# A change to a kernel

A Trainium2 kernel in raw Bass. Each change is traced through the code before it is run; then its result is given, and at the end why.

## The inputs

From the reference program:

~~~python
D_MODEL = 1024
BATCH = 1
SEQ = 512
DEPTH = 2
GRID_W = 64
CTX_LEN = 256
EPS = 1e-6
POOL_WINDOWS = (2, 4, 8, 16)
POOL_GROUPS = len(POOL_WINDOWS)
POOL_GROUP_DIM = D_MODEL // 8
POOL_WIDTH = POOL_GROUPS * POOL_GROUP_DIM
SGU_HEADS = 4
SGU_HEAD_DIM = D_MODEL // 8
SGU_WIDTH = SGU_HEADS * SGU_HEAD_DIM
CHUNK = 128
AB_IN = 2 * POOL_WIDTH + 3 * SGU_WIDTH
AB_MIX = POOL_WIDTH + SGU_WIDTH
FNET_HEADS = 4
FNET_HEAD_DIM = D_MODEL // 8
FNET_WIDTH = FNET_HEADS * FNET_HEAD_DIM
MLA_HEADS = 8
QK_NOPE = 64
QK_ROPE = 32
V_DIM = 64
Q_LORA = D_MODEL // 4
KV_LORA = D_MODEL // 8
MLA_WIDTH = MLA_HEADS * V_DIM
CD_IN = 2 * FNET_WIDTH + Q_LORA + KV_LORA + QK_ROPE + MLA_WIDTH
CD_MIX = FNET_WIDTH + MLA_WIDTH
ROPE_AXIS = QK_ROPE // 2
ROPE_BASE = 10000.0
Q_BLOCK = 128
ALPHA = (2 * DEPTH) ** 0.25
BETA = (8 * DEPTH) ** -0.25
N_EVEN = (DEPTH + 1) // 2
N_ODD = DEPTH // 2
CHUNK_2 = 64
HEAD_DIM = 64
N_HEADS_TOTAL = D_MODEL // HEAD_DIM
N_HEADS_B = N_HEADS_TOTAL // 4
def setup_inputs(seed=0):
    out = dict(first_inputs(seed))
    for name, value in second_inputs(seed + 1).items():
        if name != "x":
            out[name + "_2"] = value
    return out
def setup_inputs(seed=0):
    import zlib
    import numpy as np
    out = dict(_drawn_inputs(seed))
    spreads = {}
    factors = {'ctx': 8.0,
     'c_ctx': 5.279,
     'ab_b_mod': 8.0,
     'ab_pool_scale': 8.0,
     'ab_sgu_b': 8.0,
     'cd_b_mod': 8.0,
     'cd_q_norm': 8.0,
     'cd_kv_norm': 8.0,
     'cd_w_q_up': 6.632,
     'diff_lambda_k1_2': 8.0,
     'rel_bias_2': 2.681}
    for name, (base, spread) in spreads.items():
        noise = np.random.default_rng([zlib.crc32(name.encode()), seed]).standard_normal(out[name].shape)
        drawn = base * np.exp(spread * noise) if base else spread * noise
        out[name] = __import__('jax').numpy.asarray(drawn.astype(out[name].dtype))
    for name, factor in factors.items():
        out[name] = (out[name] * factor).astype(out[name].dtype)
    return out
~~~

## The kernel

This version passes the check below. Parts that the changes do not touch are left out, as marked.

~~~python
from contextlib import ExitStack
import math
import numpy as np
import concourse.bass as bass
from concourse import mybir
F32 = mybir.dt.float32
F32R = mybir.dt.float32r
ACT = mybir.ActivationFunctionType
ALU = mybir.AluOpType
AX = mybir.AxisListType
P = 128
D = 1024
KT = D // P
# ... lines 14 to 16 left out
NT = L // P
NC = LC // P
BANK = 512
EPS = 1e-6
DEPTH = 2
ALPHA = (2 * DEPTH) ** 0.25
# ... lines 23 to 29 left out
NEG = -1e30
CAP = 44.0
CW = 256
# ... lines 33 to 47 left out
ROPE_AT, ZERO_AT = (2, 0, 3, 1), (None, 1, 2, 0)
CD_PIECES = {n: divmod(i, 4) for i, n in enumerate((4, 6, 7, 8, 10, 12, 14, 15, 21, 22, 23, 24, 26, 27, 28, 30))}
LATE_MOD = [("ab_w_mod", c0) for c0 in range(2 * D, 3 * D, CW)] + [("cd_w_mod", c0) for c0 in range(0, 3 * D, CW)]
TAIL = 4
FAST_FROM = 2
FAST_ORDER = ((1, "A11", "a"), (6, "S2", "b"), (5, "S1", "c"), (7, "S3", "b"), (2, "A12", "a"), (3, "S4", "c"), (4, "A22", "b"))
FAST_PLACE = {"A11": 0, "A12": 1, "A22": 2, "S1": 3, "S2": 4, "S3": 5, "S4": 6}
# ... lines 55 to 60 stand in the diff
for _t in range(6):
    AB_STEPS += [("v", 7, _t), ("vn", _t), ("mod", 10 + _t)]
AB_STEPS.append(("end", 7))
MOD_BEHIND = {(1, 0, 0): (16,), (1, 0, 1): (17,), (1, 1, 0): (18, 19), (2, 0, 0): (20,), (2, 1, 0): (21,), (3, 0, 0): (22,), (3, 1, 0): (23,)}
for _i, _ch in enumerate((1, 2, 3, 4, 5, 8, 9)):
    if _ch == 9:
        AB_STEPS.append(("split_out",))
# ... lines 68 to 82 left out
    def mark(self, event):
        self.count += self.step
        self.values[event] = self.count
        return self.sem, self.step
# ... lines 87 to 145 left out
    for letter, both in (("a", "band_pair"), ("d", "diff_quad")):
        single = streams[letter]
        streams[letter] = [step for i in range(0, len(single), 2) for step in [(both, *single[i][1:]), *single[i:i + 2]]]
    for letter, both, items in (("c", "band_value_pair", bands), ("g", "diff_value_pair", diffs)):
# ... lines 150 to 191 left out
    assert all(next(rest, None) is None for rest in at.values())
# ... lines 193 to 198 left out
def build(nc, A, out):
# ... lines 200 to 204 left out
    with ctx:
# ... lines 206 to 221 left out
        stored = signal("stored", 16)
        psum_full = signal("psum_full")
# ... lines 224 to 226 left out
        cd_kept, squared, f_cs_made = signal("cd_kept"), signal("squared"), signal("f_cs_made")
# ... lines 228 to 239 left out
        biased, residual, kept_dve = signal("variance_biased"), signal("residual_step"), signal("latent_kept_by_dve")
# ... lines 241 to 247 left out
        pool_biased = signal("mean_biased_by_pool")
        consts_set, zeroed, pooled = signal("consts_set"), signal("pool_in_zeroed"), signal("pooled")
        rsqrt_made, ln_made, masked = (signal(n) for n in ("rsqrt_made", "ln_made", "band_masked"))
        bank_of, freed = {}, {}
        psum = ctx.enter_context(nc.psum_tensor("psum", [P, 8 * BANK], F32))
        def bank(b, n=BANK, off=0):
            return psum[:, b * BANK + off:b * BANK + off + n]
        def full(event, n=BANK, off=0):
            return bank(bank_of.get(event, 0), n, off)
        def rows(event, p0, p1, n=BANK, off=0):
# ... lines 258 to 264 left out
        X = sb(ctx, "X", [P, NT, D])
# ... lines 266 to 277 left out
        half = sb(ctx, "minus_half", [P, 8])
# ... lines 279 to 282 left out
        stats = sb(ctx, "stats", [P, 32])
# ... lines 284 to 290 left out
        wide = [sb(ctx, "wide", [P, D]) for _ in range(2)]
        post_g, pre_g = sb(ctx, "post_g", [P, D]), sb(ctx, "pre_g", [P, D])
# ... lines 293 to 450 left out
        def weights(key):
            nk, n = shape_of(CHUNK[key])
# ... lines 453 to 464 left out
        def stat(kind, i, a, b):
            t, width, base, n = {"rms": (stats, 3, 0, 4), "turn": (stats, 3, 12, 4), "v": (stats_first, 9, 0, 24),
                                 "ln": (stats_first, 16, 0, 10), "latent": (stats_first, 2, 160, 10), "mla": (stats_first, 4, 180, 16),
                                 "band": (stats_mix, 3, 0, 24), "diff": (stats_mix, 7, 72, 16), "ob": (stats_mix, 8, 184, 4)}[kind]
            return t[:, base + width * (i % n) + a:base + width * (i % n) + b]
# ... lines 470 to 515 left out
        def sync_program(sp):
            loaded = [0]
            def raws_to(end):
                while loaded[0] < min(end + 1, len(PLAN)):
                    c = loaded[0]
                    name, layer, kind, c0, n, _ = PLAN[c]
                    nk, width = shape_of(c)
# ... lines 523 to 533 left out
                    if c > 1:
                        before = key_of[c - 2]
                        if before[0] == "mod":
                            sp.wait_ge(*psum_full["modp", before[1]])
                        else:
                            sp.wait_ge(*w_lo_made[before])
# ... lines 540 to 548 left out
            sp.dma_start(cols[:, :], A["l_columns"]).then_inc(*cols_landed.mark("all"))
            sp.dma_start(ident[:, :], A["k_ident"]).then_inc(*ident_landed.mark("all"))
            for p in range(4):
                for n in (p, p + 4):
                    sp.dma_start(mod_w[n][:, :, :], mod_chunk("ab_w_mod", n * CW)).then_inc(*mod_landed[n].mark(n))
                sp.dma_start(X[:, p, :], A["l_x_turned"][p]).then_inc(*x_landed[p].mark("turned"))
# ... lines 555 to 557 left out
            def plain_tokens():
                sp.wait_ge(*scaled_act["xs", 3, 0])
                sp.wait_ge(*part_made["sum", ("xs", 3, 1)])
                for t in range(NT):
                    sp.dma_start(X[:, t, :], A["x"][0, t * P:(t + 1) * P, :]).then_inc(*x_landed[t].mark("all"))
                sp.wait_ge(*scaled_act["xt", NT + 1, 0])
                sp.wait_ge(*part_made["sum", ("xt", NT + 1, 1)])
                sp.dma_start(CTX[:, :, :], A["ctx"][0].rearrange("(t p) d -> p t d", p=P)).then_inc(*ctx_landed.mark("all"))
            def late(m):
                s = m % 3 if m < 12 else 0
                before = m - 1 if m > 12 else m - 3
                sp.wait_ge(*psum_full["modp", 8 + before if m > 2 else 7])
# ... lines 570 to 577 left out
            sp.dma_start(sgu_wT[:, :, :], A["l_sgu_turned"]).then_inc(*sgu_w_landed.mark("all"))
            sp.dma_start(pool_w[:, :, :], A["ab_pool_w"][0].rearrange("g c d -> c g d")).then_inc(*pool_w_landed.mark("all"))
            sp.dma_start(sgu_b[:, :, :], A["ab_sgu_b"][0].partition_broadcast(P)).then_inc(*sgu_b_landed.mark("all"))
# ... lines 581 to 608 left out
            sp.dma_start(dft_d[:, :], A["k_dft_d"]).then_inc(*dft_d_landed.mark("all"))
            sp.dma_start(dft_l[:, :, :, :, :], A["k_dft_l"].rearrange("(t p) r s l -> p t r s l", p=P)).then_inc(*dft_l_landed.mark("all"))
            q_heads = A["cd_w_q_up"][0].rearrange("(k p) (h c) -> k p h c", p=P, c=QK)
            kv_heads = A["cd_w_kv_up"][0].rearrange("p (h c) -> p h c", c=P)
            sp.wait_ge(*swap_zeroed["all"])
# ... lines 614 to 626 left out
            sp.dma_start(v_up[:, :].rearrange("p (h c) -> p h c", c=64), kv_heads[:, :, NOPE:P]).then_inc(*mla_landed.mark("all"))
# ... lines 628 to 632 left out
            def gains(s, layer):
                g = A["mix_post_g_2"] if s[0] == "mix" else A[f"ffn{s[1]}_post_g_2"]
                sp.dma_start(post_g[:, :], g[layer].partition_broadcast(P)).then_inc(*post_g_landed.mark(s))
                if s[0] == "mix":
                    sp.wait_ge(*psum_full["bv", s, 4 * NT - 1])
                if s != ("ffn", 2, DEPTH - 1):
                    after = A["mix_pre_g_2"][layer] if s[0:2] == ("ffn", 1) else A["ffn2_pre_g_2"][layer]
                    if s[0:2] == ("ffn", 2):
                        after = A["ffn1_pre_g_2"][layer + 1]
                    sp.dma_start(pre_g[:, :], after.partition_broadcast(P)).then_inc(*pre_g_landed.mark(s))
            before = None
            for layer in range(DEPTH):
                for s in (("ffn", 1, layer), ("mix", layer), ("ffn", 2, layer)):
                    begin = CHUNK["mix_in", layer, 0] if s[0] == "mix" else CHUNK["gate", s[1], layer, 0]
                    if s[0] == "ffn":
                        raws_to(begin + 4)
                        sp.wait_ge(*residual["scaled", before or "cd", NT - 1])
                        gains(s, layer)
                    if s[0] == "mix":
                        raws_to(begin + 3)
                        sp.wait_ge(*psum_full["y", before, NT - 1])
# ... lines 654 to 656 left out
                        sp.wait_ge(*residual["normed", before, NT - 1])
                        sp.dma_start(dist, A["k_distance"]).then_inc(*dist_landed.mark(layer))
                        raws_to(begin + 4)
                        sp.dma_start(sub_g[:, :], A["diff_subln_g_2"][layer].partition_broadcast(P)).then_inc(*lam_landed.mark(layer))
                        for i, name in enumerate(("q1", "k1", "q2", "k2")):
                            sp.dma_start(lam[:, i, :], A[f"diff_lambda_{name}_2"][layer].partition_broadcast(P)).then_inc(*lam_landed.mark(layer))
                        raws_to(CHUNK[s, 3])
                        sp.wait_ge(*weighed["sum", s, 4 * NT - 1])
# ... lines 665 to 673 stand in the diff
            rot = Ring(range(8))
            def claim(b, event):
                if b in holder:
                    pe.wait_ge(*freed.get(holder[b], (psum_full.sem, 1)))
                holder[b] = event
                bank_of[event] = b
                return b
            def done(m, event):
                m.then_inc(*psum_full.mark(event))
# ... lines 683 to 693 left out
            def project(event, w, j, n, hi, lo, off, width, ring):
                b = claim(ring.take(), event)
                for k in range(KT):
                    m = mm3(psum[0:n, b * BANK:b * BANK + width], w[0][:, k, j:j + n], w[1][:, k, j:j + n],
                            tokens(hi, k, off, width), tokens(lo, k, off, width), k == 0, k == KT - 1)
                done(m, event)
            def project_tokens(event, w, n, hi, lo, t, ring):
                b = claim(ring.take(), event)
                for k in range(KT):
                    m = mm3(bank(b, n), tokens(hi, k, t * P, P), tokens(lo, k, t * P, P), w[0][:, k, :], w[1][:, k, :],
                            k == 0, k == KT - 1)
                done(m, event)
            def mod_product(n, w, b=None):
                event = ("modp", n)
                b = claim(rot.take() if b is None else b, event)
                for k in range(KT):
                    p0 = 32 * (k % 4)
                    m = mm(psum[p0:p0 + 32, b * BANK:b * BANK + CW], silu_c[:, k, :], w[:, k, :], k < 4, k > KT - 5)
                done(m, event)
            def mod_turn(n, b=None):
# ... lines 714 to 716 left out
                for j in range(2):
                    m = pe.transpose(bank(b, P, P * j), mod_row[mod_turn_of(n) % 2][:, j * P:(j + 1) * P], ident[:, :])
                done(m, event)
            def turn(kind, t, src, banks=None):
                for h in range(2):
                    b = claim(banks[h] if banks else rot.take(), (kind, t, h))
                    for k in range(4):
                        m = pe.transpose(bank(b, P, k * P), src[:, (4 * h + k) * P:(4 * h + k + 1) * P], ident[:, :])
                    done(m, (kind, t, h))
            def gate_row(event):
                b = claim(rot.take(), event)
                pe.wait_ge(*diag_made[event])
                done(mm(bank(b), ones[:, :], work_tile(event)[:, :], True, True), event)
            def rms_turn(s, t):
                for h in range(2):
                    b = claim(2 * t + h, ("rt", s, t, h))
                    if h == 0:
                        pe.wait_ge(*residual["scaled", s, t])
                    for j in range(4):
                        k = 4 * h + j
                        m = pe.transpose(bank(b, P, j * P), wide[1][:, k * P:(k + 1) * P], ident[:, :])
                    done(m, ("rt", s, t, h))
            def down_part(s, nk, hi, lo, c, i, off, ready, opens, halves=(0, 1)):
                w = weights((s, c))
                for h in halves:
                    b = 2 * i + h
                    if opens:
                        claim(b, ("y", s, i, h))
                    for kk in range(2):
                        k = 2 * c + kk
                        ready(i, k, h)
                        m = mm3(bank(b), tokens(hi, k, off, P), tokens(lo, k, off, P), w[0][:, kk, h * BANK:(h + 1) * BANK],
                                w[1][:, kk, h * BANK:(h + 1) * BANK], opens and kk == 0, False)
                return m
            def down(s, nk, hi, lo, ready, follow):
                chunks = nk // 2
                last = [chunks - TAIL + c for c in range(TAIL)]
                for c in range(chunks - TAIL):
                    begin((s, c))
                    for i in range(NT):
                        m = down_part(s, nk, hi, lo, c, i, i * P, ready, c == 0)
# ... lines 758 to 763 stand in the diff
                            pe.wait_ge(*w_lo_made[s, c])
                        m = down_part(s, nk, hi, lo, c, i, i * P, ready, chunks == TAIL and n == 0)
                        if s == "cd" and i == n == 0:
                            attn_turns()
                        if n == TAIL - 1:
                            done(m, ("y", s, i))
                        elif i == NT - 1:
# ... lines 771 to 776 left out
            def keep_busy(n):
                for _ in range(n):
                    mm(bank(7, P), ones[:, :], ones[:, :], True, True)
# ... lines 780 to 812 left out
            pe.wait_ge(*ident_landed["all"])
# ... lines 814 to 905 left out
            pe.wait_ge(*pool_w_landed["all"])
# ... lines 907 to 914 left out
            pe.wait_ge(*sgu_w_landed["all"])
# ... lines 916 to 1006 left out
            pe.wait_ge(*mla_landed["all"])
# ... lines 1008 to 1014 left out
            pe.wait_ge(*dft_d_landed["all"])
            pe.wait_ge(*dft_l_landed["all"])
# ... lines 1017 to 1136 left out
            def ffn(f, layer, before, more):
# ... lines 1138 to 1147 left out
                for q, key in enumerate(fast_keys(f, layer)):
                    banks = {}
                    for product, name, to in FAST_ORDER:
# ... lines 1151 to 1155 left out
                        elif product == 6:
                            pe.wait_ge(*w_lo_made[key, "S2"])
                            if q == 0:
                                pe.wait_ge(*fast_t["lo", s])
# ... lines 1160 to 1174 left out
                def ready(i, k, h):
# ... lines 1176 to 1338 left out
            before = "cd"
            for layer in range(DEPTH):
# ... lines 1341 to 1343 left out
                before = ("ffn", 2, layer)
        def scalar_program(act):
# ... lines 1346 to 1356 left out
            def split_hi(key):
                c = CHUNK[key]
                nk, n = shape_of(c)
# ... lines 1360 to 1364 left out
                act.activation(split_tiles(key)[0][:, 0:nk * n], raw[c % 2][:, 0:nk * n], ACT.Copy).then_inc(*w_hi_made.mark(key))
# ... lines 1366 to 1383 left out
            for name in ("c", "c_ctx"):
                if name == "c":
                    act.wait_ge(*cols_landed["all"])
                    act.wait_ge(*silu_zeroed["all"])
# ... lines 1388 to 1394 left out
            def turn(kind, t, hi, off, scale, shift):
# ... lines 1396 to 1400 left out
                for k in range(4):
                    m = act.activation(wv[:, k, :], src[:, k, :], ACT.Identity, scale=scale[:, k:k + 1], bias=shift[:, k:k + 1])
# ... lines 1403 to 1407 left out
                act.activation(tokens(hi, slice(0, 4), off, P), wv, ACT.Copy).then_inc(*h_hi_made.mark(event))
# ... lines 1409 to 1411 left out
                act.activation(tokens(hi, slice(4, 8), off, P), wv, ACT.Copy).then_inc(*h_hi_made.mark(event))
            def split_hi_of(event, o, src, ready):
                act.wait_ge(*ready)
                act.activation(o, src, ACT.Copy).then_inc(*h_hi_made.mark(event))
            def gate_copy(event, s, h):
                copy(gate_rows[:, s, h * BANK:(h + 1) * BANK], event, full(event), gate_row_made)
            def normalize(s, t, tile):
                act.wait_ge(*residual["ln_bias", s, t])
                i = {"ab_x": 0, "ab_c": 4, "cd": 6}[s] + t
                act.activation(tile, tile, ACT.Identity, scale=stat("ln", i, 14, 15), bias=stat("ln", i, 15, 16)).then_inc(*normed.mark((s, t)))
            def turn_square(s, t):
                act.wait_ge(*(ln_put[t] if s == "cd" else residual["x", s, t]))
                if t:
                    act.wait_ge(*psum_full["rt", s, t - 1, 1])
                act.activation(wide[1][:, :], X[:, t, :], ACT.Square, scale=D ** -0.5,
                               accum_out=stat("turn", t, 0, 1)).then_inc(*squared.mark(("turn", s, t)))
            def turn_hi(s, t):
                for h in range(2):
                    event = ("rt", s, t, h)
# ... lines 1431 to 1438 stand in the diff
                act.activation(wide[0][:, :], psum[:, 2 * t * BANK:(2 * t + 2) * BANK], ACT.Square, scale=D ** -0.5,
                               accum_out=stat("rms", t, 0, 1)).then_inc(*squared.mark(event))
            def down(s, nk, sink, more=True, split_ff=None):
                first_chunk, chunks = CHUNK[s, 0], nk // 2
                for c in range(chunks - TAIL):
                    if c:
                        split_at(first_chunk + c + 1)
# ... lines 1446 to 1466 left out
            def features(p):
# ... lines 1468 to 1472 left out
                act.activation(w[:, :], x_turned[:, k, :], ACT.Identity, scale=scale1[:, k, 0:1], bias=mod_ab[:, k, 0:1]).then_inc(*scaled_act.mark(event))
# ... lines 1474 to 1489 left out
            for step in AB_STEPS:
# ... lines 1491 to 1502 left out
                elif kind in ("group", "made"):
# ... lines 1504 to 1506 left out
                    if ch < 2:
                        if ch == j == r == 0:
                            act.wait_ge(*zeroed["all"])
# ... lines 1510 to 1536 left out
            for ch in range(8):
# ... lines 1538 to 1541 left out
                if ch == 5:
                    for t in range(6):
                        w = work_tile(("latents", t))
                        act.wait_ge(*work_free(("latents", t)))
                        if t < NT:
                            event = ("q", t)
                            act.wait_ge(*psum_full[event])
                            act.activation(w[:, 0:LATENT_Q], full(event, 256), ACT.Square, accum_out=stat("latent", t, 0, 1)).then_inc(*squared.mark(event))
                        event = ("kv", t)
                        act.wait_ge(*psum_full[event])
                        act.activation(w[:, LATENT_Q:LATENT_Q + P], full(event, P, LATENT_Q), ACT.Square,
                                       accum_out=stat("latent", NT + t, 0, 1)).then_inc(*squared.mark(event))
# ... lines 1554 to 1614 left out
            for n in range(len(seq) + 2):
                if n in CD_PIECES:
                    split_piece(*CD_PIECES[n])
                if n < len(seq):
# ... lines 1619 to 1623 left out
                    act.activation(probs[n % 2][:, :], psum[:, b * BANK:b * BANK + LA], ACT.Exp, bias=stat("mla", n, 1, 2), scale=SC,
                                   accum_out=stat("mla", n, 2, 3)).then_inc(*exp_made.mark(("mla", hd, t)))
# ... lines 1626 to 1653 left out
            def ffn(f, layer, before, more):
                s = ("ffn", f, layer)
                used = []
                def gate(k, half_, n):
# ... lines 1658 to 1661 left out
                    elif before == "cd":
                        act.wait_ge(*residual[max((e for e in work_order if work_number[e] % 3 == u), key=work_number.get)])
# ... lines 1664 to 1678 left out
                def keep(q, product, to, name):
                    act.wait_ge(*psum_full["fast", s, q, product])
                    b = bank_of.get(("fast", s, q, to), 0)
                    act.activation(fast_stage(q, name), bank(b, quarter), ACT.Copy).then_inc(*fast_kept.mark((s, q, name)))
# ... lines 1683 to 1735 left out
            def mixing(layer, before):
                s = ("mix", layer)
                def put(c0, half_, off, n):
                    dst, scale = feature[c0]
# ... lines 1740 to 1748 left out
                for step in MIX_ORDER["act"]:
# ... lines 1750 to 1765 left out
                    elif kind == "band_scores":
# ... lines 1767 to 1769 left out
                        act.activation(w, w, ACT.Exp, bias=stat("band", i, 0, 1), scale=-1.0, accum_out=stat("band", i, 1, 2)).then_inc(*exp_made.mark(("a", s, i)))
# ... lines 1771 to 1776 left out
                    elif kind == "diff_scores":
                        _, i, h, t = step
                        for mp in range(2):
                            w = (map1 if mp else map0)[i % 2][:, 0:(t + 1) * P]
                            act.wait_ge(*maxed["b", s, i, mp])
                            act.activation(w, w, ACT.Exp, bias=stat("diff", i, mp, mp + 1), scale=-1.0, accum_out=stat("diff", i, 2 + mp, 3 + mp)).then_inc(
# ... lines 1783 to 1845 left out
        def vector_program(dve):
            def split_lo(key):
                c = CHUNK[key]
                nk, n = shape_of(c)
                hi, lo = split_tiles(key)
# ... lines 1851 to 1856 left out
            def split_first(key, rest):
                c, at = CHUNK[key], slice(2 * CW, KT * CW) if rest else slice(0, 2 * CW)
                hi, lo = split_tiles(key)
# ... lines 1860 to 1862 left out
            def split_columns(key, j):
                c = CHUNK[key]
                hi, lo, whole = (t[:, 0:KT * CW].rearrange("p (k n) -> p k n", k=KT)[:, :, j * P:(j + 1) * P] for t in (*split_tiles(key), raw[c % 2]))
                dve.wait_ge(*w_hi_made[key])
                dve.tensor_tensor(lo, whole, hi.bitcast(F32), ALU.subtract).then_inc(*w_lo_made.mark(key if j else (key, "first")))
            def split_piece(c, i):
                key = ("cd", c)
                hi, lo = split_tiles(key)
# ... lines 1871 to 1874 left out
            def split_lo_of(event, o, src, hi):
                dve.wait_ge(*h_hi_made[event])
                dve.tensor_tensor(o, src, hi.bitcast(F32), ALU.subtract).then_inc(*h_lo_made.mark(event))
            def bias_variance(event, a, scale, weight=1.0):
                dve.tensor_scalar(a, a, scale / weight ** 2, EPS / weight ** 2, ALU.mult, ALU.add).then_inc(*biased.mark(event))
            dve.memset(silu_c[:, :, :], 0.0).then_inc(*silu_zeroed.mark("all"))
            def mod_turn(n):
                dst, name, ch = mods(n)
                event = ("modt", n)
                if n == 0:
                    dve.wait_ge(*cols_landed["all"])
# ... lines 1886 to 1914 left out
            def layer_norm(s, t, tile, grow, g_row):
# ... lines 1916 to 1918 left out
                else:
                    dve.wait_ge(*(x_landed[t] if s == "ab_x" else ctx_landed)["all"])
# ... lines 1921 to 1926 left out
                for h in range(2):
                    w, sl = work_tile(("lnw", s, t, h)), slice(h * BANK, (h + 1) * BANK)
                    dve.wait_ge(*work_free(("lnw", s, t, h)))
                    dve.tensor_tensor(w[:, :], y[:, sl], grow[:, sl], ALU.mult).then_inc(*residual.mark(("gated", s, t, h)))
                    freed["y", s, t, h] = residual["gated", s, t, h]
                    dve.wait_ge(*residual["gated", s, t, h])
                    dve.scalar_tensor_tensor(out=tile[:, sl], in0=tile[:, sl], scalar=ALPHA, in1=w[:, :], op0=ALU.mult,
                                             op1=ALU.add).then_inc(*residual.mark(("lnw", s, t, h)))
                dve.wait_ge(*residual["lnw", s, t, 1])
                for h in range(2):
                    m = dve.bn_stats(stat("ln", i, 6 * h, 6 * h + 6), tile[:, h * BANK:(h + 1) * BANK])
                m.then_inc(*residual.mark(("stats", s, t)))
                dve.wait_ge(*residual["stats", s, t])
                dve.bn_aggr(stat("ln", i, 12, 14), stat("ln", i, 0, 12)).then_inc(*residual.mark(("aggr", s, t)))
                dve.wait_ge(*residual["aggr", s, t])
                bias_variance(("ln", s, t), stat("ln", i, 13, 14), 1.0)
                if s == "cd":
# ... lines 1944 to 1946 left out
                    dve.scalar_tensor_tensor(out=tile, in0=tile, scalar=stat("ln", i, 12, 13), in1=g_row[:, :], op0=ALU.subtract,
                                             op1=ALU.mult).then_inc(*residual.mark(("gain", s, t)))
                    if t == NT - 1:
                        split_columns(("up", 1, 0, 0), 0)
                    dve.wait_ge(*residual["gain", s, t])
                    dve.wait_ge(*rsqrt_made["ln", s, t])
                    dve.scalar_tensor_tensor(out=tile, in0=tile, scalar=stat("ln", i, 14, 15), in1=cd_b[:, :], op0=ALU.mult,
# ... lines 1954 to 1957 left out
                dve.wait_ge(*rsqrt_made["ln", s, t])
                dve.scalar_tensor_tensor(out=stat("ln", i, 15, 16), in0=stat("ln", i, 12, 13), scalar=-1.0, in1=stat("ln", i, 14, 15),
                                         op0=ALU.mult, op1=ALU.mult).then_inc(*residual.mark(("ln_bias", s, t)))
            def turn_scale(s, t):
                if t == 0:
                    dve.wait_ge(*pre_g_landed[s])
                dve.wait_ge(*rsqrt_made["turn", s, t])
                dve.scalar_tensor_tensor(out=wide[1][:, :], in0=X[:, t, :], scalar=stat("turn", t, 2, 3), in1=pre_g[:, :], op0=ALU.mult,
                                         op1=ALU.mult).then_inc(*residual.mark(("scaled", s, t)))
            def turn_lo(s, t):
                for h in range(2):
                    event = ("rt", s, t, h)
# ... lines 1970 to 1976 stand in the diff
                dve.wait_ge(*rsqrt_made[event])
                dve.scalar_tensor_tensor(out=w[:, :], in0=y, scalar=stat("rms", t, 2, 3), in1=post_g[:, :], op0=ALU.mult,
                                         op1=ALU.mult).then_inc(*residual.mark(("normed", s, t)))
                for h in range(2):
                    freed["y", s, t, h] = residual["normed", s, t]
                dve.wait_ge(*residual["normed", s, t])
                dve.tensor_tensor(X[:, t, :], X[:, t, :], w[:, :], ALU.add).then_inc(*residual.mark(("x", s, t)))
            def down(s, nk, sink, more=True, split_ff=None):
                first_chunk, chunks = CHUNK[s, 0], nk // 2
# ... lines 1986 to 2033 left out
            def v_norms(t):
# ... lines 2035 to 2046 left out
                dve.wait_ge(*rsqrt_made["v", t])
# ... lines 2048 to 2103 left out
            for n, event in enumerate(AB_MID):
                if event == ("sgu", 0, 0):
                    split_at(CHUNK["ab_out", 1])
                    dve.wait_ge(*u_gated_made["gb", 9, 1, 1])
                    dve.wait_ge(*sgu_b_landed["all"])
# ... lines 2109 to 2137 left out
            def rms_latent(event, i, w, ps, scale):
                dve.wait_ge(*squared[event])
                bias_variance(event, stat("latent", i, 0, 1), scale)
                dve.wait_ge(*rsqrt_made[event])
# ... lines 2142 to 2164 left out
            def x_rows(t):
# ... lines 2166 to 2169 left out
                dve.tensor_tensor(X[:, t, :], X[:, t, :], ab_g[:, :], ALU.mult).then_inc(*ln_made.mark(("gain", t)))
                dve.wait_ge(*ln_made["gain", t])
                dve.tensor_tensor(X[:, t, :], X[:, t, :], ab_b[:, :], ALU.add).then_inc(*ln_made.mark(("ab_x", t)))
            for ch in range(8):
# ... lines 2174 to 2180 left out
                if ch == 5:
                    for t in range(6):
                        w = work_tile(("latents", t))
                        if t < NT:
                            event = ("q", t)
                            dve.wait_ge(*squared["kv", t])
# ... lines 2187 to 2249 left out
            for n in range(len(seq) + 2):
                if n < len(seq):
# ... lines 2252 to 2254 left out
                    dve.tensor_reduce(stat("mla", n, 0, 1), psum[:, b * BANK:b * BANK + LA], AX.X, ALU.max).then_inc(*maxed.mark(("raw", event)))
                    dve.wait_ge(*maxed["raw", event])
                    dve.tensor_scalar(stat("mla", n, 1, 2), stat("mla", n, 0, 1), -SC, None, ALU.mult).then_inc(*maxed.mark(("mla", *seq[n])))
# ... lines 2258 to 2261 left out
                if 0 <= n - 1 < len(seq):
# ... lines 2263 to 2267 left out
                    dve.tensor_copy(probsT[(n - 1) % 2][:, BANK:LA], full(event, LA - BANK)).then_inc(*turned_dve.mark(("mla", hd, t)))
                    freed[event] = turned_dve["mla", hd, t]
                    dve.reciprocal(stat("mla", n - 1, 3, 4), stat("mla", n - 1, 2, 3)).then_inc(*summed.mark(("mla", hd, t)))
# ... lines 2271 to 2304 left out
            def ffn(f, layer, before, more):
# ... lines 2306 to 2332 left out
                def lo_blocks(key, name):
                    dve.wait_ge(*w_hi_made[key, name])
                    if name == "A1":
                        dst, hi = [w_split[slot_of[key]][j][:, 0:2 * L].rearrange("p (k n) -> p k n", k=KT) for j in (1, 0)]
                        src = raw[CHUNK[key] % 2][:, :].rearrange("p (k n) -> p k n", k=KT)[:, :, 0:P]
                    else:
                        hi, dst, _ = fast_weights(key, "A22")
                        src = fast_block(key, 1, 1)
                    dve.tensor_tensor(dst, src, hi.bitcast(F32), ALU.subtract).then_inc(*w_lo_made.mark((key, name)))
                def lo_mixed(key, name):
# ... lines 2343 to 2345 left out
                    hi, lo, plain = fast_weights(key, name)
                    dve.tensor_tensor(lo, plain, hi.bitcast(F32), ALU.subtract).then_inc(*w_lo_made.mark(key if name == "S4" else (key, name)))
# ... lines 2348 to 2369 left out
                def first_block(q):
                    dve.wait_ge(*psum_full["fast", s, q, 3])
                    dve.wait_ge(*fast_summed[s, q, "half", "5"])
                    dve.tensor_tensor(places(q)[0], fast_stage(q, "6"), full(("fast", s, q, "c"), quarter), ALU.add).then_inc(*fast_summed.mark((s, q, "12")))
                    freed["fast", s, q, "c"] = fast_summed[s, q, "12"]
                def last_blocks(q):
# ... lines 2376 to 2391 left out
                    if not gates:
# ... lines 2393 to 2395 left out
                        dve.tensor_tensor(rest, rest, wide[q % 2][:, quarter:], ALU.mult).then_inc(*fast_summed.mark((s, q, "end")))
# ... lines 2397 to 2407 left out
                m.then_inc(*fast_t.mark(("lo", s)))
# ... lines 2409 to 2439 left out
            def mixing(layer, before):
# ... lines 2441 to 2443 left out
                def lambda_sums():
                    dve.wait_ge(*lam_landed[layer])
                    for i in range(2):
                        dve.tensor_tensor(lam[:, 2 * i, :], lam[:, 2 * i, :], lam[:, 2 * i + 1, :], ALU.mult).then_inc(*lam_made.mark((s, i)))
                        dve.wait_ge(*lam_made[s, i])
                        dve.tensor_reduce(lam_s[:, i:i + 1], lam[:, 2 * i, :], AX.X, ALU.add).then_inc(*lam_made.mark(("sums", s)))
# ... lines 2450 to 2455 left out
                for step in MIX_ORDER["dve"]:
# ... lines 2457 to 2465 left out
                    elif kind == "band_scores":
# ... lines 2467 to 2479 left out
                        if width > near:
                            dve.tensor_scalar(w[:, 0:width - near], full(event, width - near), far[:, h:h + 1], None, ALU.add, ALU.min,
                                              accum_out=lowest).then_inc(*biased_in.mark(("far", event)))
                            dve.wait_ge(*biased_in["far", event])
                        dve.tensor_tensor_reduce(out=w[:, width - near:width], in0=full(event, near, width - near), in1=band_bias[:, h, 256 - near:256],
                                                 scale=1.0, scalar=lowest if width > near else -NEG, op0=ALU.add, op1=ALU.min,
                                                 accum_out=lowest).then_inc(*maxed.mark(("a", s, i)))
# ... lines 2487 to 2498 left out
                    elif kind == "diff_scores":
                        _, i, h, t = step
                        width = (t + 1) * P
                        for mp in range(2):
# ... lines 2503 to 2511 left out
                            dve.tensor_tensor_reduce(out=w, in0=dist[:, L - width:L], in1=full(event, width), scale=slope_of(h), scalar=-NEG, op0=ALU.add,
                                                     op1=ALU.min, accum_out=stat("diff", i, mp, mp + 1)).then_inc(*maxed.mark(("b", s, i, mp)))
                            freed[event] = maxed["b", s, i, mp]
                    elif kind == "diff_weights":
# ... lines 2516 to 2521 left out
                        dve.reciprocal(stat("diff", i, 4, 6), stat("diff", i, 2, 4)).then_inc(*summed.mark(("b", s, i)))
# ... lines 2523 to 2584 left out
                    elif kind == "assemble_gain":
                        t = step[1]
                        ov = o_tok[:, t, 384:640].rearrange("p (h c) -> p h c", h=4)
                        dve.wait_ge(*rsqrt_made["ob", s, t])
                        dve.tensor_tensor(ov, ov, stat("ob", t, 4, 8).unsqueeze(2).broadcast_to([P, 4, 64]), ALU.mult).then_inc(*ob_step.mark(("normed", s, t)))
                        dve.wait_ge(*ob_step["normed", s, t])
                        dve.tensor_tensor(ov, ov, sub_g[:, :].unsqueeze(1).broadcast_to([P, 4, 64]), ALU.mult).then_inc(*ob_step.mark(("done", s, t)))
# ... lines 2592 to 2607 left out
        def gpsimd_program(pool):
            def rsqrt(event, o, a, n):
                pool.wait_ge(*biased[event])
                pool.tensor_tensor(o, a, half[:, 0:n], ALU.pow).then_inc(*rsqrt_made.mark(event))
            pool.memset(ones[:, :], 1.0).then_inc(*consts_set.mark("ones"))
            pool.memset(half[:, :], -0.5).then_inc(*consts_set.mark("half"))
            pool.wait_ge(*consts_set["half"])
            pool.wait_ge(*psum_full["modp", 7])
            pool.memset(pooled_in[:, :, :], 0.0).then_inc(*zeroed.mark("all"))
# ... lines 2617 to 2635 left out
            def ln_deviation(s, t):
                i = {"ab_x": 0, "ab_c": 4, "cd": 6}[s] + t
                rsqrt(("ln", s, t), stat("ln", i, 14, 15), stat("ln", i, 13, 14), 1)
# ... lines 2639 to 2642 left out
            pool.memset(swap[:, :], 0.0).then_inc(*swap_zeroed.mark("all"))
            for t in range(6):
                for kind in ("q", "kv") if t < NT else ("kv",):
                    i = t + NT * (kind == "kv")
                    rsqrt((kind, t), stat("latent", i, 1, 2), stat("latent", i, 0, 1), 1)
            pool.wait_ge(*psum_full["kv", 5])
            pool.wait_ge(*rsqrt_made["kv", 5])
# ... lines 2650 to 2654 left out
            for i in range(1, 4):
                pool.wait_ge(*slots_zeroed[("query", i - 1) if i > 1 else ("key", 3)])
                pool.memset(qT[i][32 * ZERO_AT[i]:32 * ZERO_AT[i] + 32, :], 0.0).then_inc(*slots_zeroed.mark(("query", i)))
            pool.wait_ge(*slots_zeroed["query", 3])
            def mean_rsqrt(event, kind, t, weight=1.0):
                pool.wait_ge(*squared[event])
                pool.tensor_scalar(stat(kind, t, 1, 2), stat(kind, t, 0, 1), 1.0 / weight ** 2, EPS / weight ** 2, ALU.mult,
# ... lines 2662 to 2667 stand in the diff
                ln_deviation("cd", t)
            for layer in range(DEPTH):
                for s in (("ffn", 1, layer), ("mix", layer), ("ffn", 2, layer)):
                    before = {"mix": ("ffn", 1, layer)}.get(s[0])
                    if s[0] == "ffn":
                        before = ("mix", layer) if s[1] == 2 else ("cd" if layer == 0 else ("ffn", 2, layer - 1))
                    mean_rsqrt(("turn", before, 3), "turn", 3)
                    if s[0] == "mix":
# ... lines 2676 to 2680 left out
                        for step in MIX_ORDER["pool"]:
                            if step[0] == "assemble_norm":
                                t = step[1]
                                rsqrt(("ob", s, t), stat("ob", t, 4, 8), stat("ob", t, 0, 4), 4)
                            elif step[0] == "out_end":
                                mean_rsqrt(("y", s, step[1]), "rms", step[1])
                            elif step[0] == "square":
                                mean_rsqrt(("turn", s, step[1]), "turn", step[1])
                    last = s == ("ffn", 2, DEPTH - 1)
                    if s[0] == "ffn":
# ... lines 2691 to 2697 stand in the diff
            s.count = 0
        block = ctx.enter_context(nc.Block())
        block.sync(sync_program)
        block.tensor(tensor_program)
        block.scalar(scalar_program)
        block.vector(vector_program)
        block.gpsimd(gpsimd_program)
def shape_constants():
# ... lines 2706 to 2762 left out
~~~

## The check

Each version is built for the chip and then run in the instruction-level simulator with its race detector on. The run must end, and the outputs must be finite and agree with the reference within bounds. A version can fail by a data race, a semaphore race, a deadlock, NaN or inf, wrong values, a read of memory that it has not written, or a refusal by the build. The simulator fills memory that was never written with NaN and refuses most reads of bytes that still belong to an earlier tile.

## Change 1, to the kernel above

~~~diff
--- before.py
+++ after.py
@@ -55,6 +55,7 @@
 STARTS = {0: 0, 1: 512, 3: 896, 2: 1024}
 ROWS = {t: STARTS[NT - 1 - t] for t in range(NT)}
 SW = 1280
+LAST = ("ffn", 2, DEPTH - 1)
 MOD_FIRST = (0, 4, 1, 5, 2, 6, 3, 7)
 AB_STEPS = [("turn", 5), ("made", 0, 0, 0), ("made", 0, 1, 0), ("mod", 8), ("v", 6, 4), ("v", 6, 5), ("end", 6), ("split", 7),
             ("group", 0, 0, 1), ("group", 0, 1, 1), ("end", 0), ("split", 1), ("mod", 9)]
@@ -665,9 +666,12 @@
                         gains(s, layer)
                     before = s
             raws_to(len(PLAN))
-            for t in range(NT):
+            for t in range(NT - 1):
                 sp.wait_ge(*residual["x", before, t])
                 sp.dma_start(out[0, t * P:(t + 1) * P, :], X[:, t, :]).then_inc(*stored.mark("all"))
+            for h in range(2):
+                sp.wait_ge(*residual["x", before, NT - 1, h])
+                sp.dma_start(out[0, (NT - 1) * P:, h * BANK:(h + 1) * BANK], X[:, NT - 1, h * BANK:(h + 1) * BANK]).then_inc(*stored.mark("all"))
             sp.wait_ge(*stored["all"])
         def tensor_program(pe):
             holder = {}
@@ -758,6 +762,12 @@
                     done(m, ("chunk", s, c))
                     end((s, c))
                 for i in range(NT):
+                    if s == LAST and i == NT - 1:
+                        for h in range(2):
+                            for c in last:
+                                m = down_part(s, nk, hi, lo, c, i, i * P, ready, False, (h,))
+                            done(m, ("y", s, i, "half") if h == 0 else ("y", s, i))
+                        continue
                     order = last if i or chunks == TAIL else [last[0], last[2], last[3], last[1]]
                     for n, c in enumerate(order):
                         if i == 0:
@@ -1431,8 +1441,18 @@
                     act.wait_ge(*psum_full[event])
                     act.activation(main_hi[:, 4 * h:4 * h + 4, t * P:(t + 1) * P], full(event).rearrange("p (k n) -> p k n", k=4),
                                    ACT.Copy).then_inc(*h_hi_made.mark(event))
+            def last_squares(t):
+                act.wait_ge(*residual["x", LAST, t - 1])
+                for h in range(2):
+                    event = ("y", LAST, t, "half") if h == 0 else ("y", LAST, t)
+                    act.wait_ge(*psum_full[event])
+                    act.activation(wide[1][:, h * BANK:(h + 1) * BANK], bank(2 * t + h), ACT.Square, scale=2 * D ** -0.5,
+                                   accum_out=stats[:, 24 + h:25 + h]).then_inc(*squared.mark(event))
             def residual_square(s, t):
                 event = ("y", s, t)
+                if s == LAST and t == NT - 1:
+                    last_squares(t)
+                    return
                 if t:
                     act.wait_ge(*residual["x", s, t - 1])
                 act.wait_ge(*psum_full[event])
@@ -1970,7 +1990,22 @@
                     ks, at = slice(4 * h, 4 * h + 4), slice(t * P, (t + 1) * P)
                     split_lo_of(event, main_lo[:, ks, at], full(event).rearrange("p (k n) -> p k n", k=4), main_hi[:, ks, at])
                     freed[event] = h_lo_made[event]
+            def last_add(t):
+                dve.wait_ge(*residual["x", LAST, t - 1])
+                for h in range(2):
+                    sl = slice(h * BANK, (h + 1) * BANK)
+                    dve.wait_ge(*psum_full[("y", LAST, t, "half") if h == 0 else ("y", LAST, t)])
+                    dve.tensor_tensor(wide[0][:, sl], bank(2 * t + h), post_g[:, sl], ALU.mult).then_inc(*residual.mark(("gained", LAST, t, h)))
+                dve.wait_ge(*residual["gained", LAST, t, 1])
+                dve.wait_ge(*rsqrt_made["y", LAST, t])
+                for h in range(2):
+                    sl = slice(h * BANK, (h + 1) * BANK)
+                    dve.scalar_tensor_tensor(out=X[:, t, sl], in0=wide[0][:, sl], scalar=stat("rms", t, 2, 3), in1=X[:, t, sl], op0=ALU.mult,
+                                             op1=ALU.add).then_inc(*residual.mark(("x", LAST, t, h)))
             def residual_add(s, t):
+                if s == LAST and t == NT - 1:
+                    last_add(t)
+                    return
                 event, y, w = ("y", s, t), psum[:, 2 * t * BANK:(2 * t + 2) * BANK], wide[0]
                 if t == 0:
                     dve.wait_ge(*post_g_landed[s])
@@ -2662,6 +2697,14 @@
                                    ALU.add).then_inc(*pool_biased.mark(event))
                 pool.wait_ge(*pool_biased[event])
                 pool.tensor_tensor(stat(kind, t, 2, 3), stat(kind, t, 1, 2), half[:, 0:1], ALU.pow).then_inc(*rsqrt_made.mark(event))
+            def last_rsqrt(t):
+                pool.wait_ge(*squared["y", LAST, t, "half"])
+                pool.tensor_scalar(stat("rms", t, 0, 1), stats[:, 24:25], 1.0, 4 * EPS, ALU.mult, ALU.add).then_inc(*pool_biased.mark(("y", LAST, t, "half")))
+                pool.wait_ge(*pool_biased["y", LAST, t, "half"])
+                pool.wait_ge(*squared["y", LAST, t])
+                pool.tensor_tensor(stat("rms", t, 1, 2), stat("rms", t, 0, 1), stats[:, 25:26], ALU.add).then_inc(*pool_biased.mark(("y", LAST, t)))
+                pool.wait_ge(*pool_biased["y", LAST, t])
+                pool.tensor_tensor(stat("rms", t, 2, 3), stat("rms", t, 1, 2), half[:, 0:1], ALU.pow).then_inc(*rsqrt_made.mark(("y", LAST, t)))
             for t in range(NT):
                 if t:
                     mean_rsqrt(("turn", "cd", t - 1), "turn", t - 1)
@@ -2691,7 +2734,10 @@
                         for t in range(NT):
                             if t and not last:
                                 mean_rsqrt(("turn", s, t - 1), "turn", t - 1)
-                            mean_rsqrt(("y", s, t), "rms", t, 0.5)
+                            if last and t == NT - 1:
+                                last_rsqrt(t)
+                            else:
+                                mean_rsqrt(("y", s, t), "rms", t, 0.5)
         for program in (sync_program, tensor_program, scalar_program, vector_program, gpsimd_program):
             program(Tally())
         for s in signals:
~~~

### Trace

1. The diff, hunk by hunk.
 - Module: adds `LAST = ("ffn", 2, DEPTH - 1)`, which is ("ffn", 2, 1).
 - sync: the final store is 3 whole tiles plus two half rows of `X[:, 3, :]`. It waits on `residual["x", before, 3, h]` and marks `stored`.
 - tensor `down`: for LAST and i = 3 it runs h outer and chunk inner, over banks 6 and 7, and marks `("y", s, 3, "half")` and `("y", s, 3)` on `psum_full`.
 - scalar: `last_squares` reads bank 6 then 7, writes the halves of `wide[1]` and `stats[:, 24:26]`, and marks `squared`.
 - vector: `last_add` reads bank 6 then 7 and `post_g`, writes `wide[0]` and then `X[:, 3, sl]`, and marks `residual`.
 - gpsimd: `last_rsqrt` reads stats 24 and 25, writes rms slots 0 to 2 for t = 3, and marks `pool_biased` and `rsqrt_made`. The call site picks it for last and t = 3.

2. Store. Is every DMA counted? Three marks plus two marks on `stored`, step 16, make 80. `mark("all")` overwrites the value each time, so `sp.wait_ge(*stored["all"])` waits for 80. No intermediate value of `stored` is used, so sharing the semaphore does no harm. Rows are 384:512 and columns 0:512 and 512:1024, so `out` is covered exactly. After the loop `before = s` is LAST, and `last_add` marks `("x", LAST, t, h)`, the same key.

3. Tensor queue. For i = 0 the old branch waits on `w_lo_made[s, c]` for each of the four tail chunks, so the weights are present at i = 3. At h = 0, four chunks of two kk steps go to bank 6 and the last matmul increments `psum_full`. At h = 1 the same goes to bank 7. The Trainium skill (TensorE: Matmul & The Clock Gate) says matmuls start and complete in program order, so the half event covers all of bank 6.

4. Does `continue` drop something needed? It skips the marks under `elif i == NT - 1:` for the first three tail chunks, whose full text is partly left out. Those marks let later chunks reuse buffers. LAST is the final item in `for layer in range(DEPTH)`, and `raws_to(len(PLAN))` has no chunk beyond its own tail. The loader's waits use `w_lo_made[before]`, or `psum_full["modp", before[1]]` for a "mod" key. No printed wait asks for the skipped events.

5. `opens` is passed as False. The old call passes `chunks == TAIL and n == 0`. If the ffn had exactly four down chunks, bank 6 would never be claimed or cleared. The ffn width is in left-out lines, so this is not decided here. With more than four chunks, chunk 0 opens every bank in the first loop, and False is right.

6. Arithmetic. Old: scale D^-0.5 gives the mean square m, and weight 0.5 makes it 4m + 4·EPS. New: `scale=2 * D ** -0.5` gives 4·(half sum)/D for each half. Pool adds 4·EPS to the first and then adds the second, which gives 4m + 4·EPS. The power -0.5 is unchanged. The vector result is (y·post_g)·r + X, the same product in another order. The values agree.

7. Stats columns. `stats` is [P, 32]. rms uses 3·4 = 12 columns from 0, and turn uses 12 from 12, ending at 23. Columns 24 and 25 are free as far as the printed lines show. Scalar writes 24 before `squared["y", LAST, 3, "half"]` and 25 before `squared["y", LAST, 3]`. Pool waits for each before the read. Its own chain passes through `pool_biased` each time, which meets the Pool rule on dependent instructions.

8. `wide[0]`. Scalar writes it as Square output for t = 2, and vector writes `w` for t = 2 and adds it to X. `last_add` first waits on `residual["x", LAST, 2]`, which is behind `normed`, which is behind `rsqrt_made` for t = 2, which is behind scalar's square. At t = 3 scalar writes `wide[1]` instead, so the two outputs are disjoint. Both halves of `wide[0]` are ordered before the final pass: `dve.wait_ge(*residual["gained", LAST, t, 1])` follows both writes in one FIFO queue.

9. `wide[1]`. Earlier writers include `turn_square` and `turn_scale`, and `rms_turn` on PE is an earlier reader. Vector also uses `wide[q % 2]` in the fast products. All of these come before LAST's down product. Scalar waits on both residual x for t = 2 and `psum_full`, which cover vector and PE.

10. `post_g` and X. Vector waited on `post_g_landed` at t = 0 of the same s. In LAST's down product X tile 3 is read and rewritten by vector only, and the store waits for each half. Operands are PSUM with SBUF for the multiply, then two SBUF inputs with a pointer scalar, all starting at partition 0. One PSUM input is legal.

11. Bank access between scalar and vector. The old order: scalar squares banks 6 and 7, Pool makes the rsqrt, and vector reads after `dve.wait_ge(*rsqrt_made[event])`. That chain separated the two readers. The new scalar line is `act.wait_ge(*psum_full[event])` and then an activation of `bank(2 * t + h)`. The new vector line is `dve.wait_ge(*psum_full[("y", LAST, t, "half") if h == 0 else ("y", LAST, t)])` and then `tensor_tensor` from `bank(2 * t + h)`.

12. Is there another edge between them? At h = 0 both engines wait on exactly two things: `residual["x", LAST, 2]` and the half event. Both instructions are released together, on bank 6, 128 partitions, 512 fp32 each. Neither waits for `squared` or `gained` of the other. At h = 1 both wait on `("y", LAST, 3)` and read bank 7, again with nothing between them. Vector's `rsqrt_made` wait comes only after both of its reads.

13. Does read against read matter? The Trainium skill (PSUM — Partial Sum Buffer) says ScalarE-read with VectorE-read on one bank and quadrant raises `PSUM_COLLISION` and that the colliding readers mostly get wrong data. The printed paths elsewhere order such pairs: `split_lo_of` waits `h_hi_made` before re-reading the bank, and the latents wait `squared["kv", t]`. The changed pair removes that ordering. Whether the detector counts two reads as a bank conflict is not shown.

14. PE against the readers: while scalar and vector read bank 6, PE writes bank 7. The banks differ, so this closes. PE is finished with bank 7 before the second event.

15. Deadlock check: PE waits for neither reader in tile 3. Vector waits on Pool, Pool on scalar, and scalar on PE plus vector's earlier tile. No cycle.

16. Weighing. Store, arithmetic, stats and the wide buffers close, and `opens` is undecided only through unseen width. The one fault in the printed lines is the pair of unordered reads of bank 6, then bank 7, by scalar and vector, released by the same events. It is met first at bank 6. The forecast is a PSUM bank conflict, with real doubt about whether read against read is reported.

Verdict before the run: it fails with a data race (chance of passing: 42 in 100).

### Result

The version failed with a data race.

~~~text
PsumBankConflict: PSUM bank conflict (core 0): Activation READ(psum) and the earlier DVE READ(psum) both use PSUM bank 6, partitions 0-31, and nothing orders them: the earlier instruction is DVE instruction #2758 and engine Activation is only synchronized with DVE instructions through #2757.
Prior Instruction I-28395 : DVE TensorTensor wait:S[psum_full]>=1414 out=[dt.float32@wide_36_set:[[1024, 128], [1, 512]]] in=[dt.float32@psum_set+3072:[[4096, 128], [1, 512]], dt.float32@post_g_38_set:[[1024, 128], [1, 512]]] op=AluOpType.mult  update:S[residual_step]++1
Current Instruction I-22823 : ACT Activation wait:S[psum_full]>=1414 out=[dt.float32@wide_37_set:[[1024, 128], [1, 512]], dt.float32@stats_28_set+24:[[32, 128], [1, 1]]] in=[dt.float32@psum_set+3072:[[4096, 128], [1, 512]], 0, 0.0625, 0] func=ActivationFunctionType.Square  update:S[squared]++1
~~~

## Trying a fix

Steps 11 and 12 found this: both instructions wait for `psum_full` at 1414. The DVE operand's offset 3072 is 6·512, bank 6, and ACT's scale 0.0625 marks `last_squares`. Waiting on `squared` orders both halves, so bank 7 is mended as well.

~~~diff
--- before.py
+++ after.py
@@ -1995,5 +1995,5 @@
                 for h in range(2):
                     sl = slice(h * BANK, (h + 1) * BANK)
-                    dve.wait_ge(*psum_full[("y", LAST, t, "half") if h == 0 else ("y", LAST, t)])
+                    dve.wait_ge(*squared[("y", LAST, t, "half") if h == 0 else ("y", LAST, t)])
                     dve.tensor_tensor(wide[0][:, sl], bank(2 * t + h), post_g[:, sl], ALU.mult).then_inc(*residual.mark(("gained", LAST, t, h)))
                 dve.wait_ge(*residual["gained", LAST, t, 1])
~~~

Each `squared` increment belongs to the activation that reads the bank, so DVE starts its read after ACT has finished, and ACT's own `psum_full` wait carries the matmuls' order along. ACT waits only for tile 2's residual and PE, so no cycle arises. What remains is a later fault in the final adds, Pool chain or half stores that the stop at bank 6 hid; those lines traced clean, so passing is likely. Chance of passing: 90 in 100.

The patched version passed the check.

The run confirms that ordering the readers clears the check; it does not show a chip, where the patched version was not run. The patch is a cure: VectorE reads each bank only after ScalarE's read of it has completed. It gives up the simultaneous reads of one bank, and nothing else of the change: the half-row products still come before the `rsqrt_made` wait.

## Why change 1 failed

The rule that decides the case is in the message and in the Trainium skill (PSUM — Partial Sum Buffer): two engines on one bank and quadrant must be ordered, reads against reads included. Before the change `dve.wait_ge(*rsqrt_made[event])` protected the read, since it follows Pool's wait on `squared`. A chip is exposed too: that page measured this pair raising `PSUM_COLLISION` and mostly returning wrong data when the accesses overlap.

The trace in hindsight. Steps 11 and 12 decided it and hold. Bank 7 had the same missing order by the code; the message does not name it. The result settles step 13's doubt: the checker does count read against read. Step 5 rested on the unseen ffn width, step 4 partly on left-out marks, and step 7 on columns 24 and 25 being free in the printed lines. The patched version leaves those lines unchanged, so none of them fails the check there.

To carry over. When a change moves a PSUM access ahead of a wait that came through another engine's result, check that some wait still orders the two engines wherever they share a bank and a 32-partition quadrant, even when both only read.
